# A change to a kernel

A Trainium2 kernel in Tile. Each change is traced through the code before it is run; then its result is given, and at the end why.

## The inputs

From the reference program:

~~~python
D_MODEL = 1024
BATCH = 1
SEQ = 2048
DEPTH = 1
GRID_W = 64
CTX_LEN = 256
N_DA_HEADS = 4
DA_HEAD_DIM = 64
DA_V_DIM = 2 * DA_HEAD_DIM
QK_WIDTH = N_DA_HEADS * 2 * DA_HEAD_DIM
ATTN_WIDTH = N_DA_HEADS * DA_V_DIM
N_FOURIER_GROUPS = 4
FOURIER_GROUP_DIM = 128
FOURIER_WIDTH = N_FOURIER_GROUPS * FOURIER_GROUP_DIM
MIX_WIDTH = ATTN_WIDTH + FOURIER_WIDTH
IN_PROJ_WIDTH = 2 * QK_WIDTH + ATTN_WIDTH + FOURIER_WIDTH
ROPE_THETA = 10000.0
ROPE_AXIS_DIM = DA_HEAD_DIM // 2
Q_BLOCK = 128
N_GROUPS = 4
EXPERTS_PER_GROUP = 8
N_EXPERTS = N_GROUPS * EXPERTS_PER_GROUP
TOP_K = 2
D_EXPERT = 512
MOE_BLOCK = 128
N_MOD = 6
EPS = 1e-6
kernel_name = 'hybrid_diffattn_fnet_hmoe_dit_block'
_drawn_inputs = setup_inputs
def setup_inputs(seed: int = 0) -> dict:
    key = jax.random.key(seed)
    ks = jax.random.split(key, 24)
    f32 = jnp.float32
    nrm = lambda k, shape, std: jax.random.normal(k, shape, f32) * std
    L = DEPTH
    return {
        'x': nrm(ks[0], (BATCH, SEQ, D_MODEL), 1.0),
        'c': nrm(ks[1], (BATCH, D_MODEL), 1.0),
        'ctx': nrm(ks[2], (BATCH, CTX_LEN, D_MODEL), 1.0),
        'c_ctx': nrm(ks[3], (D_MODEL,), 1.0),
        'w_ada': nrm(ks[4], (L, D_MODEL, N_MOD * D_MODEL), 0.5 * D_MODEL ** -0.5),
        'b_ada': nrm(ks[5], (L, N_MOD * D_MODEL), 0.02),
        'g_mix_norm': 1.0 + nrm(ks[6], (L, D_MODEL), 0.02),
        'g_ffn_norm': 1.0 + nrm(ks[7], (L, D_MODEL), 0.02),
        'w_in': nrm(ks[8], (L, D_MODEL, IN_PROJ_WIDTH), D_MODEL ** -0.5),
        'lambda_q1': nrm(ks[9], (L, DA_HEAD_DIM), 0.1),
        'lambda_k1': nrm(ks[10], (L, DA_HEAD_DIM), 0.1),
        'lambda_q2': nrm(ks[11], (L, DA_HEAD_DIM), 0.1),
        'lambda_k2': nrm(ks[12], (L, DA_HEAD_DIM), 0.1),
        'g_subln': 1.0 + nrm(ks[13], (L, DA_V_DIM), 0.02),
        'w_fourier': nrm(ks[14], (L, N_FOURIER_GROUPS, FOURIER_GROUP_DIM, FOURIER_GROUP_DIM), FOURIER_GROUP_DIM ** -0.5),
        'w_out': nrm(ks[15], (L, MIX_WIDTH, D_MODEL), MIX_WIDTH ** -0.5),
        'w_router_group': nrm(ks[16], (L, D_MODEL, N_GROUPS), D_MODEL ** -0.5),
        'b_router_group': nrm(ks[17], (L, N_GROUPS), 0.01),
        'w_router_expert': nrm(ks[18], (L, D_MODEL, N_EXPERTS), D_MODEL ** -0.5),
        'b_router_expert': nrm(ks[19], (L, N_EXPERTS), 0.01),
        'w_gate': nrm(ks[20], (L, N_EXPERTS, D_MODEL, D_EXPERT), D_MODEL ** -0.5),
        'w_up': nrm(ks[21], (L, N_EXPERTS, D_MODEL, D_EXPERT), D_MODEL ** -0.5),
        'w_down': nrm(ks[22], (L, N_EXPERTS, D_EXPERT, D_MODEL), D_EXPERT ** -0.5),
        'g_final': 1.0 + nrm(ks[23], (D_MODEL,), 0.02),
    }
def setup_inputs(seed=0):
    import zlib
    import numpy as np
    out = dict(_drawn_inputs(seed))
    spreads = {}
    factors = {'ctx': 2.986,
     'g_mix_norm': 7.957,
     'g_ffn_norm': 4.597,
     'lambda_q1': 8.0,
     'lambda_k1': 8.0,
     'lambda_q2': 4.203,
     'lambda_k2': 7.792,
     'g_subln': 8.0,
     'b_router_group': 8.0,
     'b_router_expert': 8.0,
     'g_final': 2.912}
    for name, (base, spread) in spreads.items():
        noise = np.random.default_rng([zlib.crc32(name.encode()), seed]).standard_normal(out[name].shape)
        drawn = base * np.exp(spread * noise) if base else spread * noise
        out[name] = __import__('jax').numpy.asarray(drawn.astype(out[name].dtype))
    for name, factor in factors.items():
        out[name] = (out[name] * factor).astype(out[name].dtype)
    return out
~~~

## The kernel

This version passes the check below. Parts that the changes do not touch are left out, as marked.

~~~python
import math
from contextlib import ExitStack
import numpy as np
import concourse.bass as bass
import concourse.tile as tile
from concourse import mybir
from concourse.masks import make_identity
F32 = mybir.dt.float32
F32R = mybir.dt.float32r
I32 = mybir.dt.int32
AF = mybir.ActivationFunctionType
OP = mybir.AluOpType
AX = mybir.AxisListType
PSUM = bass.MemoryType.PSUM
N, D, NC = 2048, 1024, 256
NT, ND = N // 128, D // 128
# ... lines 17 to 20 left out
NE, NG, EG, DE = 32, 4, 8, 512
# ... lines 22 to 61 left out
def split(nc, hi, lo, src):
    nc.scalar.activation(hi, src, AF.Copy)
    nc.vector.tensor_sub(lo, src, hi.bitcast(F32))
# ... lines 65 to 70 left out
    nc.gpsimd.tensor_tensor(out, out, G.mhalf, op=OP.pow)
def bcast(ap, parts=128):
    return bass.AP(tensor=ap.tensor, offset=ap.offset, ap=[[0, parts]] + list(ap.ap))
def stage_ada(tc, A, G, pool, pa, P):
    nc = tc.nc
    with tc.tile_pool(name="boot", bufs=8, reuse_waits="tile") as boot, \
            tc.tile_pool(name="pb", bufs=4, space=PSUM, reuse_waits="tile") as pb:
        def load(src, j):
            out = []
            for u in range(2):
                out.append(boot.tile([128, 4, 512], F32, name="boot"))
                nc.sync.dma_start(out[u], src[u * 512:(u + 1) * 512, j * 512:(j + 1) * 512]
                                  .rearrange("(t p) n -> p t n", p=128))
            return out
# ... lines 85 to 88 left out
        key = load(A["w_in"][0], 1)
# ... lines 90 to 101 left out
        rows = {}
        def products(j):
            rows[j] = pb.tile([2, 512], F32, name="pmod")
# ... lines 105 to 115 left out
        def total(j):
            acc, rows[j] = rows[j], pb.tile([2, 512], F32, name="pmod")
# ... lines 118 to 134 left out
        G.mod = pool.tile([128, 2 * ND, 2], F32, name="mod")
        nc.vector.tensor_add(G.mod, p, gb[:, :2 * ND, None].to_broadcast([128, 2 * ND, 2]))
        G.gs = pool.tile([128, ND, 2], F32, name="gs")
        nc.vector.tensor_scalar(G.gs, G.mod[:, ND:, :], 1.0, math.sqrt(D), op0=OP.add, op1=OP.mult)
        nc.vector.tensor_mul(G.gs, G.gs, gb[:, 2 * ND:, None].to_broadcast([128, ND, 2]))
def stage_in(tc, A, S, G, wp, raw, P, first):
    nc = tc.nc
    with ExitStack() as ctx:
        wk = ctx.enter_context(tc.tile_pool(name="wk", bufs=2, reuse_waits="tile"))
        pt = ctx.enter_context(tc.tile_pool(name="pt", bufs=2, space=PSUM, reuse_waits="tile"))
        pm = ctx.enter_context(tc.tile_pool(name="pm", bufs=5, space=PSUM, reuse_waits="tile"))
        wh, wl = P.wh, P.wl
# ... lines 147 to 154 left out
        def start(src, t, queue=nc.sync):
            x = wk.tile([128, D], F32, name="x")
            queue.dma_start(x, src[t * 128:(t + 1) * 128, :])
            ss = wk.tile([128, 3], F32, name="ss")
            for u in range(2):
                sq = wk.tile([128, 4, 128], F32, name="hf", bufs=1)
                nc.scalar.activation(sq.rearrange("p t n -> p (t n)"), x[:, u * 512:(u + 1) * 512], AF.Square,
                                     accum_out=ss[:, u:u + 1])
# ... lines 163 to 189 left out
            rt = wk.tile([128, 2, DH], F32, name="rt")
# ... lines 191 to 216 left out
        def store(p, i):
            z = halves(128)
            split(nc, z[:, 0], z[:, 1], p)
            nc.sync.dma_start(S.v[:, i].rearrange("x p v -> p x v"), z.bitcast(F32))
# ... lines 221 to 243 left out
        order = [b * 4 + t for t in range(4) for b in range(4)]
        tiles = [(A["ctx"][0], t, 1) for t in range(2)] + [(A["x"][0], t, 0) for t in order]
# ... lines 246 to 343 left out
def stage_attn(tc, A, S, G, kv, head, q0, late):
# ... lines 345 to 359 left out
    with ExitStack() as outer, ExitStack() as ctx:
        sm = outer.enter_context(tc.tile_pool(name="sm", bufs=4, reuse_waits="tile"))
        ep = outer.enter_context(tc.tile_pool(name="ep", bufs=2, reuse_waits="tile"))
        ps = outer.enter_context(tc.tile_pool(name="aps", bufs=2, space=PSUM, reuse_waits="tile"))
        oe = outer.enter_context(tc.tile_pool(name="oe", bufs=1, reuse_waits="tile"))
        oc = outer.enter_context(tc.tile_pool(name="oc", bufs=1, reuse_waits="tile"))
        late.manual.enter_context(tc.manual_schedule())
        at = ctx.enter_context(tc.tile_pool(name="at", bufs=8, reuse_waits="tile"))
        wk = ctx.enter_context(tc.tile_pool(name="awk", bufs=2, reuse_waits="tile"))
        P = Out(tc, A, S, G, kv, ep, oe, ps)
        P.sm, P.late = sm, late
        KV, Q, E, ST, AT, O = {}, {}, {}, {}, {}, {}
# ... lines 372 to 374 left out
        def load_q(g):
            Q[g] = sm.tile([128, 2, 2, 256], F32R, name="q", bufs=3)
            load_queries(nc, S, Q[g], g)
        def score(i, c):
# ... lines 379 to 394 left out
            nc.vector.tensor_scalar(E[i][m][:, c * CH:(c + 1) * CH].rearrange("p (u k) -> p u k", u=2), p[:, :, :hw],
                                    -SC, None, op0=OP.mult, op1=OP.min,
                                    accum_out=st[:, 3 * m + c:3 * m + c + 1])
# ... lines 398 to 400 left out
        def expo(i, m, u):
# ... lines 402 to 404 left out
            nc.scalar.activation(e, e, AF.Exp, scale=-1.0, bias=st[:, 6 + m:7 + m],
                                 accum_out=st[:, 8 + 2 * u + m:9 + 2 * u + m])
# ... lines 407 to 418 left out
        def scale(i, c, engine):
            e = E[i][1][:, c * CH:(c + 1) * CH]
            w = ST[i][:, 17:18]
            if engine == "act":
                nc.scalar.activation(e, e, AF.Copy, scale=w)
            elif engine == "dve":
                nc.vector.tensor_scalar(e, e, w, None, op0=OP.mult)
            else:
                nc.gpsimd.tensor_mul(e, e, w.to_broadcast([128, CH]))
# ... lines 428 to 435 left out
            p = ps.tile([128, 3, 128], F32, name="tp", bufs=3)
# ... lines 437 to 462 left out
                t.p = ps.tile([128, 2], F32, name="tp", bufs=3)
# ... lines 464 to 469 left out
                t.p = ps.tile([128, 256], F32, name="tp", bufs=3)
# ... lines 471 to 485 left out
        def put(s, order, f, *a):
            at_slot.setdefault(s, []).append((order, f, a))
# ... lines 488 to 517 left out
        def early(t):
            if t == 0:
                P.load(t, *P.queries())
            elif t == 1:
                P.load(t, *(oe.tile([128, ND, 128], F32R, name=n) for n in ("oh", "ol")))
# ... lines 523 to 536 left out
        for step, slot in enumerate((3, 5, 11, 16, 21)):
# ... lines 538 to 546 left out
def attn_lambda(A, G, nc, t):
    v = t[:, :4 * DH].rearrange("p (i d) -> p i d", i=4)
    e, g, junk = t[:, 256:258], t[:, 258:259], t[:, 320:384]
# ... lines 550 to 553 left out
    for i in range(2):
        nc.vector.scalar_tensor_tensor(junk, v[:, 2 * i], 1.0, v[:, 2 * i + 1], op0=OP.mult, op1=OP.mult,
                                       accum_out=e[:, i:i + 1])
    nc.scalar.activation(e, e, AF.Exp)
    G.lam = G.pool.tile([128, 1], F32, name="lam")
    nc.vector.tensor_scalar(G.lam, e[:, 1:2], e[:, 0:1], -0.2, op0=OP.subtract, op1=OP.add)
    G.gsub = G.pool.tile([128, 1], F32, name="gsub")
# ... lines 561 to 584 left out
class Spectra:
    def __init__(self, tc, A, S, kv):
        self.nc, self.A, self.S, self.kv = tc.nc, A, S, kv
        self.wh, self.wl = {}, {}
# ... lines 589 to 594 left out
    def room(self, name):
        if name[1] not in "AB":
            return self.wp.tile([128, ND, 512], F32R, name=name)
        t = kv_tile(self.kv, name)
        self.spare[name] = t[:2, ND * 512:]
        return t[:, :ND * 512].rearrange("p (t n) -> p t n", t=ND)
# ... lines 601 to 610 left out
        A, nc = self.A, self.nc
# ... lines 612 to 627 left out
        self.rows, self.sign = self.spare["kA"], self.spare["vA"]
# ... lines 629 to 637 left out
def stage_fourier(tc, A, S, G, wp, raw, P):
    nc = tc.nc
    T, F, pair, cw = P.T, P.F, P.pair, P.cw
    with ExitStack() as ctx:
        tb = ctx.enter_context(tc.tile_pool(name="ftb", bufs=1, reuse_waits="tile"))
        wk = ctx.enter_context(tc.tile_pool(name="fwk", bufs=2, reuse_waits="tile"))
        ps = ctx.enter_context(tc.tile_pool(name="fps", bufs=6, space=PSUM, reuse_waits="tile"))
        pu = ctx.enter_context(tc.tile_pool(name="fpu", bufs=1, space=PSUM, reuse_waits="tile"))
        rows, odd = P.rows, P.sign
# ... lines 647 to 651 left out
        R, last = {}, {}
        def spectrum(x, g):
# ... lines 654 to 665 left out
            if x == 0:
                nc.tensor.matmul(p, rows[:, gs], odd, start=False, stop=True)
                pl = pu.tile([128, 2], F32, name="pl")
                for n in range(4):
                    for y, f in enumerate((fh, fl)):
                        nc.tensor.matmul(pl, f[:, n, gs], sign[:, n // 2, :], start=n + y == 0, stop=n == 3 and y == 1)
                last[g] = tb.tile([128, 1], F32, name="last", bufs=4)
                nc.vector.tensor_copy(last[g], pl[:, 0:1])
            split(nc, R[x][0][:, g, :], R[x][1][:, g, :], p)
        def mix(par, g):
            uv = []
            for x in range(2):
                p = ps.tile([128, 512], F32, name="pf")
                rh, rl = R[par + 2 * x]
                mm3(nc, p, cw[x].h[:, g, :], cw[x].l[:, g, :], rh[:, g, :], rl[:, g, :], True, True)
                uv.append(p)
# ... lines 682 to 689 left out
            if par == 0:
                pl = pu.tile([128, 2], F32, name="pl2")
                nc.tensor.matmul(pl[:, 0:1], cw[0].h[:, g, :].bitcast(F32), last[g], start=True, stop=False)
                nc.tensor.matmul(pl[:, 0:1], cw[0].l[:, g, :].bitcast(F32), last[g], start=False, stop=True)
# ... lines 694 to 713 left out
        for g in range(H):
            spectrum(3, g)
            if g:
                mix(1, g - 1)
        mix(1, H - 1)
    return head, q
# ... lines 720 to 725 stand in the diff
        self.tc, self.A, self.S, self.G, self.ps = tc, A, S, G, ps
        self.kv, self.ep, self.oe = kv, ep, oe
        self.L, self.raw, self.w = {}, {}, {}
    def weights(self, j, step):
        nc = self.tc.nc
        if step == 0:
# ... lines 732 to 738 left out
        u = step - 1
# ... lines 740 to 746 left out
        split(nc, h[:, u], l[:, u], self.raw[j][:, u])
    def shared(self, step):
        nc, S = self.tc.nc, self.S
        if step == 0:
# ... lines 751 to 753 left out
        elif step == 1:
            self.x = {u: self.raw[1][:, u] for u in range(2)}
        elif step == 2:
            self.sh2, self.x[2] = (self.raw[2][:, u] for u in range(2))
            nc.sync.dma_start(self.sh2, bcast(S.mod[0, D:2 * D]))
        elif step == 3:
            gf, self.x[3] = (self.raw[3][:, u] for u in range(2))
            nc.sync.dma_start(gf, bcast(self.A["g_ffn_norm"][0]))
            nc.vector.tensor_scalar(self.g2, self.g2, 1.0, math.sqrt(D), op0=OP.add, op1=OP.mult)
            nc.vector.tensor_mul(self.g2, self.g2, gf)
# ... lines 764 to 769 left out
    def load(self, t, h, l):
        nc = self.tc.nc
        L = self.L[t] = K()
        L.h, L.l, L.p = h, l, {}
        ts = slice(t * 128, (t + 1) * 128)
        nc.sync.dma_start(h.bitcast(F32), self.S.mh[:, :, ts].rearrange("c p n -> p c n"))
        nc.sync.dma_start(l.bitcast(F32), self.S.ml[:, :, ts].rearrange("c p n -> p c n"))
    def load_x(self, t):
        L = self.L[t]
        L.x = self.x[t % 4]
        self.tc.nc.sync.dma_start(L.x, self.A["x"][0, t * 128:(t + 1) * 128, :])
    def project(self, t, g):
        L = self.L[t]
        c, d = divmod(g, ND)
        if d == 0:
            L.p[c] = self.ps.tile([128, 2, 512], F32, name="s")[:, 0, :]
# ... lines 786 to 789 left out
    def constants(self, wp, rt):
        A, S, G = self.A, self.S, self.G
        nc = self.tc.nc
        self.wr = wp.tile([128, ND, NG + NE], F32, name="wr")
        nc.scalar.dma_start(self.wr[:, :, :NG], A["w_router_group"][0].rearrange("(t p) g -> p t g", p=128))
        nc.scalar.dma_start(self.wr[:, :, NG:], A["w_router_expert"][0].rearrange("(t p) g -> p t g", p=128))
        self.br = wp.tile([128, NG + NE], F32, name="br")
        for src, a, n in ((A["b_router_group"], 0, NG), (A["b_router_expert"], NG, NE)):
# ... lines 798 to 800 left out
        none = wp.tile([128, fill], I32, name="none")
# ... lines 802 to 804 left out
        def iota(shape, name, pattern, base=0, mult=0, pool=wp):
            ti = rt.tile(shape, I32, name="ti", bufs=1)
            nc.gpsimd.iota(ti, pattern=pattern, base=base, channel_multiplier=mult)
            tf = pool.tile(shape, F32, name=name)
# ... lines 809 to 812 left out
        dif = iota([128, 128], "dif", [[1, 128]], mult=-1, pool=rt)
        self.tri = wp.tile([128, 128], F32, name="tri")
        nc.vector.tensor_scalar(self.tri, dif, 0.0, None, op0=OP.is_gt)
        self.low = wp.tile([NE, NE], F32, name="low")
        nc.vector.tensor_scalar(self.low, dif[:NE, :NE], 0.0, None, op0=OP.is_lt)
        nc.vector.tensor_copy(G.before, self.tri[:NE, :NE])
        nc.vector.tensor_scalar(G.rk, dif[:NE, 0:1], -1.0, None, op0=OP.mult)
# ... lines 820 to 825 stand in the diff
    def residual(self, t, c):
        nc, L = self.tc.nc, self.L[t]
        cs = slice(c * 512, (c + 1) * 512)
        nc.vector.tensor_mul(L.p[c], L.p[c], self.gt1[:, cs])
        nc.vector.tensor_add(L.x[:, cs], L.p[c], L.x[:, cs])
    def squares(self, t, c):
        nc, L = self.tc.nc, self.L[t]
        if c == 0:
            L.h2 = self.wk.tile([128, D], F32, name="h2")
            L.ss = self.rt.tile([128, 3], F32, name="ss")
        cs = slice(c * 512, (c + 1) * 512)
        nc.scalar.activation(L.h2[:, cs], L.x[:, cs], AF.Square, accum_out=L.ss[:, c:c + 1])
    def norm(self, t):
        nc, L = self.tc.nc, self.L[t]
        ts = slice(t * 128, (t + 1) * 128)
        r = L.ss[:, 2:3]
        nc.vector.tensor_scalar(r, L.ss[:, 0:1], L.ss[:, 1:2], D * EPS, op0=OP.add, op1=OP.add)
        nc.gpsimd.tensor_tensor(r, r, self.G.mhalf, op=OP.pow)
        nc.scalar.dma_start(self.S.x1[ts, :], L.x)
        for c in range(2):
            cs = slice(c * 512, (c + 1) * 512)
            nc.vector.scalar_tensor_tensor(L.h2[:, cs], L.x[:, cs], r, self.g2[:, cs], op0=OP.mult, op1=OP.mult)
            nc.vector.tensor_add(L.h2[:, cs], L.h2[:, cs], self.sh2[:, cs])
        nc.scalar.dma_start(self.S.h2[ts, :], L.h2)
    def turn(self, t, u):
        nc, L = self.tc.nc, self.L[t]
        if u == 0:
            L.t = self.wk.tile([128, ND, 128], F32, name="hT")
        p = self.ps.tile([128, 4, 128], F32, name="tp", bufs=3)
# ... lines 855 to 858 left out
    def logits(self, t):
        nc, L = self.tc.nc, self.L[t]
        L.pl = self.ps.tile([128, NG + NE], F32, name="po", bufs=1)
        for d in range(ND):
            nc.tensor.matmul(L.pl, L.t[:, d, :], self.wr[:, d, :], start=d == 0, stop=d == ND - 1)
    def route(self, t):
        nc, rt, L = self.tc.nc, self.rt, self.L[t]
        lg = rt.tile([128, NG + NE], F32, name="lg")
        nc.vector.tensor_add(lg, L.pl, self.br)
        gl = lg[:, :NG]
        def first(vals, n, name, off=None):
            m = rt.tile([128, 1], F32, name=name + "m")
            nc.vector.tensor_reduce(m, vals, axis=AX.X, op=OP.max)
            w = rt.tile([128, n], F32, name=name + "w", bufs=3)
            nc.vector.scalar_tensor_tensor(w, vals, m, self.left[:, NE - n:], op0=OP.is_equal, op1=OP.mult)
            i = rt.tile([128, 1], F32, name=name + "i")
            nc.vector.tensor_reduce(i, w, axis=AX.X, op=OP.max)
            if off is None:
                nc.vector.tensor_scalar(w, w, i, None, op0=OP.is_equal)
            else:
                nc.vector.tensor_scalar(w, w, i, off, op0=OP.not_equal, op1=OP.mult)
            return m, w
# ... lines 881 to 893 left out
        L.oh = (o1, o2)
        L.both = rt.tile([128, NE], F32, name="both", bufs=3)
# ... lines 896 to 900 left out
        L.ex, L.gsum = ex, gsum
    def gates(self, t):
        nc, rt, L = self.tc.nc, self.rt, self.L[t]
        den = rt.tile([128, 1], F32, name="den")
        nc.vector.scalar_tensor_tensor(den, L.ex, 1.0, L.gsum, op0=OP.add, op1=OP.mult)
        L.pk = rt.tile([128, 2, 2], F32, name="pk", bufs=3)
# ... lines 907 to 909 left out
    def places(self, t):
        nc, rt, G, L = self.tc.nc, self.rt, self.G, self.L[t]
        L.pp = self.ps.tile([128, NE], F32, name="tp", bufs=3)
        nc.tensor.matmul(L.pp, G.ones, G.total, start=True, stop=False)
        nc.tensor.matmul(L.pp, self.tri, L.both, start=False, stop=True)
# ... lines 915 to 918 left out
        for c in range(2):
            jk = rt.tile([128, NE], F32, name="jk")
            nc.vector.scalar_tensor_tensor(jk, L.oh[c], 1.0, ad, op0=OP.mult, op1=OP.mult, accum_out=dst[:, c:c + 1])
        L.at = rt.tile([128, 2], I32, name="dsti")
        nc.vector.tensor_copy(L.at, dst)
    def enter(self, t):
        nc, L = self.tc.nc, self.L[t]
        for c in range(2):
            nc.gpsimd.indirect_dma_start(
                out=self.S.list, out_offset=bass.IndirectOffsetOnAxis(ap=L.at[:, c:c + 1], axis=0),
                in_=L.pk[:, c, :].bitcast(I32), in_offset=None)
    def lead(self):
        nc, G, rt = self.tc.nc, self.G, self.rt
        p = self.ps.tile([1, NE], F32, name="tp", bufs=3)
        nc.tensor.matmul(p, G.ones[:, 0:1], G.total, start=True, stop=True)
        m = rt.tile([1, 2], F32, name="lm")
        nc.vector.tensor_reduce(m[:, 0:1], p, axis=AX.X, op=OP.max)
        w = rt.tile([1, NE], F32, name="lw")
        nc.vector.scalar_tensor_tensor(w, p, m[:, 0:1], self.left[0:1, :], op0=OP.is_equal, op1=OP.mult)
        nc.vector.tensor_reduce(m[:, 1:2], w, axis=AX.X, op=OP.max)
        self.extra = rt.tile([1, NE], F32, name="extra")
        nc.vector.tensor_scalar(self.extra, w, m[:, 1:2], 4.0 * N, op0=OP.is_equal, op1=OP.mult)
        nc.vector.tensor_scalar(G.lead, m[:, 1:2], -1.0, float(NE), op0=OP.mult, op1=OP.add)
        G.first = nc.values_load(G.lead, engines=(mybir.EngineType.Pool, mybir.EngineType.SP),
                                 min_val=0, max_val=NE - 1)
        G.pieces = [load_weights(nc, self.A, G.raw, G.first, m, c) for c in range(2) for m in "gu"]
    def ranks(self):
        nc, G, rt = self.tc.nc, self.G, self.rt
        p = self.ps.tile([NE, NE + 4], F32, name="po", bufs=1)
# ... lines 948 to 955 left out
        gt = rt.tile([NE, NE], F32, name="gt")
        eq = rt.tile([NE, NE], F32, name="eq")
        rank = rt.tile([NE, 1], F32, name="rank")
        nc.vector.scalar_tensor_tensor(eq, cnt[:, :NE], col, self.low, op0=OP.is_equal, op1=OP.mult)
        nc.vector.scalar_tensor_tensor(gt, cnt[:, :NE], col, eq, op0=OP.is_gt, op1=OP.add)
        nc.vector.tensor_reduce(rank, gt, axis=AX.X, op=OP.add)
# ... lines 962 to 969 stand in the diff
        self.G.raw = self.late.enter_context(self.tc.tile_pool(name="mraw", bufs=4, side="right", reuse_waits="tile"))
        def load(t):
            if t % 3 == 2:
                self.load(t, *self.third)
            elif t % 3 == 1:
                self.load(t, *(self.oe.tile([128, ND, 128], F32R, name=n) for n in ("oh", "ol")))
            else:
                self.load(t, *self.queries())
            self.load_x(t)
# ... lines 979 to 988 left out
        end = NT - 1
        for t in range(NT):
            late = max(t + 1, ready)
            g = 4 if t + 1 < ready else 10
            side.setdefault((late, g), []).append(lambda t=t: self.turn(t, 0))
            side.setdefault((late, g + 2), []).append(lambda t=t: self.turn(t, 1))
            late, g = (ready, 14) if t + 2 == ready else (t + 2, 2)
            side.setdefault((late, g), []).append(lambda t=t: routed(t))
            late, g = (ready + 1, 6) if t + 2 == ready else (t + 2, 13)
            side.setdefault((late, g), []).append(lambda t=t: self.places(t))
            side.setdefault((late, 16), []).append(lambda t=t: self.enter(t))
        side.setdefault((end, 1), []).append(self.lead)
        load(ready + 1)
        for t in range(ready):
            finish(t)
        for t in range(ready, NT):
            if t + 2 < NT:
                load(t + 2)
# ... lines 1007 to 1035 left out
def overflow(tc, G, rt, ps):
    nc = tc.nc
    def psum(shape):
        return ps.tile([128, 4, 128], F32, name="mt").rearrange("p a b -> p (a b)")[:shape[0], :shape[1]]
    pc = psum([NE, 2])
    nc.tensor.matmul(pc, G.perm, G.two, start=True, stop=True)
# ... lines 1042 to 1050 left out
    step = rt.tile([NE, 1], F32, name="step")
    for r in range(1, NE):
        if CAPS[r - 1] > CAPS[r]:
            nc.vector.tensor_scalar(step, G.rk, float(r), float(CAPS[r - 1] - CAPS[r]), op0=OP.is_lt, op1=OP.mult)
            nc.vector.tensor_add(cap, cap, step)
# ... lines 1056 to 1058 left out
    nc.vector.tensor_scalar(t, jf, 128.0, over, op0=OP.mult, op1=OP.is_lt)
    nb = rt.tile([NE, 1], F32, name="nb")
    nc.vector.tensor_reduce(nb, t, axis=AX.X, op=OP.add)
# ... lines 1062 to 1071 left out
    nc.vector.tensor_scalar(a, jf, st[:, 0:1], None, op0=OP.is_ge)
# ... lines 1073 to 1075 left out
    nc.vector.tensor_scalar(r, jf, st[:, 0:1], 128.0, op0=OP.subtract, op1=OP.mult)
    lrow = rt.tile([NE, 1], F32, name="lrow")
    nc.vector.scalar_tensor_tensor(lrow, ec[:, 0:1], float(ROWS), cap, op0=OP.mult, op1=OP.add)
    nc.vector.scalar_tensor_tensor(r, r, lrow, a, op0=OP.add, op1=OP.mult)
# ... lines 1080 to 1086 left out
def load_weights(nc, A, pool, e, m, c):
    kt, w = (4, 512) if m == "d" else (ND, 256)
    src = A[{"g": "w_gate", "u": "w_up", "d": "w_down"}[m]][0][bass.ds(e, 1)]
    t = pool.tile([128, kt, w], F32, name="mraw")
    nc.sync.dma_start(t, src.rearrange("e (t p) n -> p (e t) n", p=128)[:, :, c * w:(c + 1) * w])
    return t
class Final:
    def __init__(self, tc, A, S, G, out, wp, wk, ahead):
        self.tc, self.A, self.S, self.G, self.out = tc, A, S, G, out
        self.rooms = {"mraw": (G.raw, 4), "wh": (wp, ahead + 2), "wl": (wp, ahead + 1)}
        self.wk = wk
        self.x = {}
    def room(self, name):
        pool, bufs = self.rooms[name]
        return pool.tile([128, 2, D], F32, name=name, bufs=bufs)
    def load(self, i, name):
        t = self.room(name)
# ... lines 1104 to 1192 stand in the diff
    with ExitStack() as ctx:
        wp = ctx.enter_context(tc.tile_pool(name="mwp", bufs=AHEAD + 2, reuse_waits="tile"))
        wk = ctx.enter_context(tc.tile_pool(name="mwk", bufs=2, reuse_waits="tile"))
        one = ctx.enter_context(tc.tile_pool(name="mone", bufs=1, reuse_waits="tile"))
        pu = ctx.enter_context(tc.tile_pool(name="mpu", bufs=2, space=PSUM, reuse_waits="tile"))
        py = ctx.enter_context(tc.tile_pool(name="mpy", bufs=2, space=PSUM, reuse_waits="tile"))
        pt = ctx.enter_context(tc.tile_pool(name="mpt", bufs=2, space=PSUM, reuse_waits="tile"))
        gt2 = one.tile([128, D], F32, name="gt2")
        nc.scalar.dma_start(gt2, bcast(S.mod[0, 3 * D:4 * D]))
        xt = [one.tile([128, D], F32, name=f"mx{i}") for i in range(3)]
        for x in xt:
            nc.gpsimd.memset(x, 0.0)
        def load(e, m, c):
            return load_weights(nc, A, G.raw, e, m, c)
        def high(raw):
            W = K()
            W.raw, W.h = raw, wp.tile(list(raw.shape), F32R, name="wh")
            return W
        def parts(W, u, which):
            k = W.raw.shape[1] // 2
# ... lines 1213 to 1216 left out
            if u == 0:
                W.l = wp.tile(list(W.raw.shape), F32R, name="wl", bufs=AHEAD + 1)
# ... lines 1219 to 1224 left out
        def block(e, cap):
            B = K()
            B.e, B.cap, B.last = e, cap, False
            B.rows = [128] if cap == 128 else [128, cap - 128]
            return B
        def entries(B, row, queue=nc.gpsimd):
            B.idx = []
            for b, n in enumerate(B.rows):
                i = wk.tile([128, 2], I32, name="idx", bufs=10)
                queue.dma_start(i[:n], S.list[bass.ds(row + b * 128, n), :])
                B.idx.append(i)
        def gather(B, tiles):
            B.x = tiles
            for x, i, n in zip(tiles, B.idx, B.rows):
                nc.gpsimd.indirect_dma_start(
                    out=x[:n], out_offset=None, in_=S.h2,
                    in_offset=bass.IndirectOffsetOnAxis(ap=i[:n, 0:1], axis=0),
                    bounds_check=N - 1, oob_is_err=False)
# ... lines 1243 to 1253 left out
        def up(B, w):
            wh, wl = w.h, w.l
# ... lines 1256 to 1281 left out
        def gated(B, c, p):
# ... lines 1283 to 1292 left out
            split(nc, B.h[:, 2 * c:2 * c + 2, :], B.l[:, 2 * c:2 * c + 2, :], a)
        def turn_a(B, c):
            if B.cap == 128:
# ... lines 1296 to 1298 left out
                split(nc, B.h[:, 2 * c:2 * c + 2, :], B.l[:, 2 * c:2 * c + 2, :], p[:, :2, :])
        def down(B, w, c):
            wh, wl = w.h, w.l
            if c == 0:
                B.y = [wk.tile([128, D], F32, name="my") for _ in B.rows]
            cs = slice(c * 512, (c + 1) * 512)
            ps = {}
            def some(b, n, u):
                if u == 0:
                    ps[b] = py.tile([128, 512], F32, name="py")
                ts = slice(b * 128, b * 128 + n)
                for f in range(2 * u, 2 * u + 2):
                    mm3(nc, ps[b][:n], B.h[:, f, ts], B.l[:, f, ts], wh[:, f, :], wl[:, f, :], f == 0, f == 3)
                if u == 1 and B.last:
                    nc.vector.scalar_tensor_tensor(B.y[b][:n, cs], ps[b][:n], B.idx[b][:n, 1:2].bitcast(F32),
                                                   gt2[:n, cs], op0=OP.mult, op1=OP.mult)
                elif u == 1:
                    nc.scalar.activation(B.y[b][:n, cs], ps[b][:n], AF.Copy, scale=B.idx[b][:n, 1:2].bitcast(F32))
            return [lambda b=b, n=n, u=u: some(b, n, u) for b, n in enumerate(B.rows) for u in range(2)]
        def scatter(B):
            for b, n in enumerate(B.rows):
                if not B.last:
                    nc.gpsimd.tensor_mul(B.y[b][:n], B.y[b][:n], gt2[:n])
                nc.gpsimd.indirect_dma_start(
# ... lines 1323 to 1329 stand in the diff
        order = [o for o in order if 0 <= o[0] < NE]
        where = {o: j for j, o in enumerate(order)}
        L = dict(enumerate(G.pieces))
        B, W = {0: block(G.first, CAPS[0])}, {}
        done = [len(L), PRE, PRE]
        def expert(k):
            if k not in B:
                r = ranks[k]
                e = nc.values_load(G.order[0:1, r:r + 1], engines=(mybir.EngineType.Pool, mybir.EngineType.SP),
                                   min_val=0, max_val=NE - 1)
                B[k] = block(e, CAPS[r])
                B[k].last = k >= NE - 2
            return B[k]
        def ahead(j):
            while done[0] <= min(j, len(order) - 1):
                k, m, c = order[done[0]]
                L[done[0]] = load(expert(k).e, m, c)
                done[0] += 1
        def weights(*o):
            j = where[o]
# ... lines 1350 to 1352 left out
            for x, dist in ((0, far), (1, max(far - 1, 1))):
                while done[1 + x] <= min(j + dist, len(order) - 1):
                    if x == 0:
                        W[done[1]] = high(L.pop(done[1]))
                    jobs += [lambda w=W[done[1 + x]], u=u, x=x: parts(w, u, x) for u in range(2)]
                    done[1 + x] += 1
            jobs = [jobs[0::2], jobs[1::2] + plan.pop(j, [])]
            return W.pop(j), jobs
        def slot(main, jobs, side=()):
            side = list(side)
            for x, f in enumerate(main):
# ... lines 1364 to 1367 left out
                if x >= 1 and side:
                    side.pop(0)()
            while side:
                side.pop(0)()
        def first(k):
            entries(expert(k), B[k].e * ROWS)
        def fetch(k):
            gather(B[k], xt[2:] if B[k].cap == 128 else xt[:2])
        plan = {}
# ... lines 1377 to 1379 left out
        for j in range(PRE):
            W[j] = high(L.pop(j))
            for x in range(4):
                parts(W[j], x // 2, x % 2)
        nc.sync.dma_start(S.hold, xt[0][0:1, 0:1])
        first(1)
        fetch(1)
        first(2)
        for f in turn(B[0]):
# ... lines 1389 to 1395 stand in the diff
                slot(main, jobs, [lambda: turn_a(B[k - 1], 1)] if k else ())
                w, jobs = weights(k, "u", 0)
                gate(B[k], p)
                p, main = up(B[k], w)
                slot(main, jobs)
                gated(B[k], 0, p)
            elif k:
                turn_a(B[k - 1], 1)
            side = turn(B[k + 1]) if k + 1 < NE else []
            if k:
                for c in range(2):
                    w, jobs = weights(k - 1, "d", c)
# ... lines 1408 to 1414 stand in the diff
            if k + 2 < NE:
                fetch(k + 2)
            if k + 3 < NE:
                first(k + 3)
            if k < NE:
                w, jobs = weights(k, "g", 1)
                p, main = up(B[k], w)
                slot(main, jobs, [lambda: turn_a(B[k], 0)] + side)
                w, jobs = weights(k, "u", 1)
                gate(B[k], p)
# ... lines 1425 to 1434 stand in the diff
                b = block(e, 128)
                entries(b, row)
                gather(b, xt[2:])
                for f in turn(b):
                    f()
                def run(parts):
                    for f in parts:
                        f()
                for c in range(2):
                    p, main = up(b, both(load(e, "g", c)))
                    run(main)
                    gate(b, p)
                    p, main = up(b, both(load(e, "u", c)))
                    run(main)
                    gated(b, c, p)
                    turn_a(b, c)
                for c in range(2):
                    run(down(b, both(load(e, "d", c)), c))
                scatter(b)
# ... lines 1454 to 1461 stand in the diff
    G.pool = const
    G.ident = const.tile([128, 128], F32, name="ident")
    make_identity(nc, G.ident)
    G.ones = const.tile([128, 128], F32, name="ones")
    nc.vector.memset(G.ones, 1.0)
    G.mhalf = const.tile([128, 1], F32, name="mhalf")
    nc.vector.memset(G.mhalf, -0.5)
    G.total = const.tile([128, NE], F32, name="total")
    G.order = const.tile([1, NE], I32, name="order")
    G.over = const.tile([1, 2, OVMAX], I32, name="over")
    G.perm = const.tile([NE, NE], F32, name="perm")
    G.before = const.tile([NE, NE], F32, name="before")
    G.two = const.tile([NE, 2], F32, name="two")
    G.rk = const.tile([NE, 1], F32, name="rk")
    G.lead = const.tile([1, 1], I32, name="lead")
    G.nover = const.tile([1, 1], I32, name="nover")
    return G
def body(tc, A, out):
    nc = tc.nc
    S = K()
    def dram(name, shape, dt=F32):
        return nc.dram_tensor(name, shape, dt, kind="Internal").ap()
    S.q, S.k = dram("q", [2, H, 2 * DH, N]), dram("k", [2, H, 2 * DH, KT * 128])
    S.v = dram("v", [2, KT, 128, 512])
    S.mh, S.ml = dram("mixh", [ND, 128, N]), dram("mixl", [ND, 128, N])
    S.fd, S.frow = dram("fd", [4, 128, 2, 3, 512]), dram("frow", [1, 2, 512])
    S.mod = dram("mod_rows", [1, 4 * D])
    S.x1, S.h2 = dram("x1", [N, D]), dram("h2", [N, D])
    S.hold = dram("hold", [1, 1])
    S.list = dram("list", [NE * ROWS, 2], I32)
    with tc.tile_pool(name="const", bufs=1) as const:
        G = mkconst(tc, const)
        late = ExitStack()
        late.manual = late.enter_context(ExitStack())
        with tc.tile_pool(name="kv", bufs=1, reuse_waits="tile") as kv:
            with tc.tile_pool(name="ada", bufs=1) as ada, ExitStack() as top:
                pa = top.enter_context(tc.tile_pool(name="pa", bufs=1, space=PSUM, reuse_waits="tile"))
                P = Spectra(tc, A, S, kv)
                first = top.enter_context(ExitStack())
                first.enter_context(tc.manual_schedule())
                stage_ada(tc, A, G, ada, pa, P)
                with tc.tile_pool(name="win", bufs=1, reuse_waits="tile") as wp, \
                        tc.tile_pool(name="raw", bufs=2, reuse_waits="tile") as raw:
                    P.wp, P.raw = wp, raw
                    stage_in(tc, A, S, G, wp, raw, P, first)
                    top.close()
                    head, q = stage_fourier(tc, A, S, G, wp, raw, P)
# ... lines 1509 to 1515 left out
def kernel(**inputs):
# ... lines 1517 to 1519 left out
    order = token_order()
# ... lines 1521 to 1524 left out
    for name, a in given.items():
        a = np.ascontiguousarray(a)
        arrays[f"in_{name}_dram"] = a
        aps[name] = nc.dram_tensor(f"in_{name}_dram", a.shape, mybir.dt.from_np(a.dtype), kind="ExternalInput").ap()
# ... lines 1529 to 1535 left out
~~~

## The check

Each version is built for the chip and then run in the instruction-level simulator with its race detector on. The run must end, and the outputs must be finite and agree with the reference within bounds. A version can fail by a data race, a semaphore race, a deadlock, NaN or inf, wrong values, a read of memory that it has not written, or a refusal by the build. The simulator fills memory that was never written with NaN and refuses most reads of bytes that still belong to an earlier tile. Tile gives a tile its slot at its first write; tiles of one tag take their slots in the order in which the code first writes them, while other ready work may be reordered; a deadlock over slots is found when the kernel is built.

## Change 1, to the kernel above

~~~diff
--- before.py
+++ after.py
@@ -720,6 +720,7 @@
 CAPS = [208] + [192] * 4 + [160] * 11 + [128] * 16
 ROWS = N + 128
 OVMAX = 32
+SWAP = 18
 NONE = 2 * N
 class Out:
     def __init__(self, tc, A, S, G, kv, ep, oe, ps):
@@ -820,6 +821,10 @@
         nc.vector.tensor_copy(G.two[:, 0:1], G.rk)
         self.j1 = wp.tile([NE, NE], F32, name="j1")
         nc.vector.tensor_scalar(self.j1, dif[:NE, :NE], G.rk, None, op0=OP.add)
+        self.group = wp.tile([NE, 1], F32, name="group")
+        nc.vector.tensor_scalar(self.group, G.rk, float(EG), None, op0=OP.is_ge)
+        for g in range(2, NG):
+            nc.vector.scalar_tensor_tensor(self.group, G.rk, float(g * EG), self.group, op0=OP.is_ge, op1=OP.add)
         self.ids = wp.tile([128, NT], I32, name="ids")
         nc.gpsimd.iota(self.ids, pattern=[[128, NT]], base=0, channel_multiplier=1)
         nc.vector.memset(G.total, 0.0)
@@ -962,8 +967,26 @@
         nc.vector.tensor_scalar(G.perm, self.j1, rank, None, op0=OP.is_equal)
         p = self.ps.tile([1, NE], F32, name="tp", bufs=3)
         nc.tensor.matmul(p, G.two[:, 0:1], G.perm, start=True, stop=True)
-        nc.vector.tensor_copy(G.order, p)
+        nc.vector.tensor_copy(G.order[:, :SWAP], p[:, :SWAP])
         nc.vector.tensor_copy(G.two[:, 1:2], cnt[:, NE + 1:NE + 2])
+        p = self.ps.tile([1, 2, NE], F32, name="tp", bufs=3)
+        nc.tensor.matmul(p[:, 0], G.two[:, 0:1], G.perm, start=True, stop=True)
+        nc.tensor.matmul(p[:, 1], self.group, G.perm, start=True, stop=True)
+        a, z = SWAP, NE - 1
+        o = rt.tile([1, 3, NE], F32, name="swap")
+        nc.vector.tensor_copy(o[:, :2], p)
+        w, s = o[:, 2, a:z], rt.tile([1, 2], F32, name="swaps")
+        nc.vector.scalar_tensor_tensor(w, o[:, 1, a:z], o[:, 1, z:], self.start[0:1, a:z],
+                                       op0=OP.not_equal, op1=OP.mult)
+        nc.vector.tensor_reduce(s[:, 0:1], w, axis=AX.X, op=OP.max)
+        nc.vector.tensor_scalar(w, w, s[:, 0:1], None, op0=OP.is_equal)
+        nc.vector.scalar_tensor_tensor(o[:, 1, a:z], w, 1.0, o[:, 0, a:z], op0=OP.mult, op1=OP.mult,
+                                       accum_out=s[:, 1:2])
+        nc.vector.tensor_scalar(w, w, o[:, 0, z - 1:z], None, op0=OP.mult)
+        nc.vector.tensor_sub(o[:, 1, a:z], o[:, 0, a:z], o[:, 1, a:z])
+        nc.vector.tensor_add(o[:, 0, a:z], o[:, 1, a:z], w)
+        nc.vector.tensor_copy(o[:, 0, z - 1:z], s[:, 1:2])
+        nc.vector.tensor_copy(G.order[:, a:], o[:, 0, a:])
     def tiles(self, ctx, ready):
         self.wk = ctx.enter_context(self.tc.tile_pool(name="owk", bufs=2, reuse_waits="tile"))
         self.rt = ctx.enter_context(self.tc.tile_pool(name="ort", bufs=2, reuse_waits="tile"))
@@ -1104,89 +1127,70 @@
         self.x[2 * i], self.x[2 * i + 1] = t[:, 0, :], t[:, 1, :]
         self.tc.nc.sync.dma_start(t, self.S.x1[i * 256:(i + 1) * 256, :].rearrange("(u p) d -> p u d", p=128))
         self.x[i, "pair"] = t
-    def square(self, x, key):
-        nc = self.tc.nc
+    def square(self, key):
+        x = self.x[key]
         n = x.shape[0]
-        ss = self.wk.tile([128, 3], F32, name="ess", bufs=20)[:n]
-        nc.scalar.activation(self.junk[:n], x, AF.Square, accum_out=ss[:, 0:1])
+        ss = self.r[key] = self.wk.tile([128, 3], F32, name="ess", bufs=20)[:n]
+        self.tc.nc.scalar.activation(self.junk[:n], x, AF.Square, accum_out=ss[:, 0:1])
+    def root(self, key):
+        nc, ss = self.tc.nc, self.r[key]
         nc.vector.tensor_scalar(ss[:, 1:2], ss[:, 0:1], 1.0 / D, EPS, op0=OP.mult, op1=OP.add)
-        nc.gpsimd.tensor_tensor(ss[:, 2:3], ss[:, 1:2], self.G.mhalf[:n], op=OP.pow)
-        self.r[key] = ss[:, 2:3]
-    def scale(self, x, key):
-        self.tc.nc.vector.scalar_tensor_tensor(x, x, self.r[key], self.gf[:x.shape[0]], op0=OP.mult, op1=OP.mult)
-    def first(self, t):
-        self.square(self.x[t], t)
-    def second(self, t):
-        self.scale(self.x[t], t)
-        if t % 2:
-            self.store(t // 2)
+        nc.gpsimd.tensor_tensor(ss[:, 2:3], ss[:, 1:2], self.G.mhalf[:ss.shape[0]], op=OP.pow)
+    def scale(self, key):
+        x = self.x[key]
+        self.tc.nc.vector.scalar_tensor_tensor(x, x, self.r[key][:, 2:3], self.gf[:x.shape[0]],
+                                               op0=OP.mult, op1=OP.mult)
+        if key in range(1, NT, 2):
+            self.store(key // 2)
     def store(self, i):
         self.tc.nc.sync.dma_start(self.out[0, i * 256:(i + 1) * 256, :].rearrange("(u p) d -> p u d", p=128),
                                   self.x[i, "pair"])
     def gather(self):
         nc = self.tc.nc
-        f30, f31 = self.room("wh"), self.room("wl")
-        self.f = [(self.B[0], b, n, f30[:n, b, :]) for b, n in enumerate(self.B[0].rows)]
-        self.f.append((self.B[1], 0, 128, f31[:, 0, :]))
-        for B, b, n, x in self.f:
+        for key, room in (("a", "wh"), ("b", "wl")):
+            x = self.x[key] = self.room(room)[:, 0, :]
             nc.gpsimd.indirect_dma_start(
                 out=x, out_offset=None, in_=self.S.x1,
-                in_offset=bass.IndirectOffsetOnAxis(ap=B.idx[b][:n, 0:1], axis=0),
+                in_offset=bass.IndirectOffsetOnAxis(ap=self.B[key].idx[0][:, 0:1], axis=0),
                 bounds_check=N - 1, oob_is_err=False)
-    def scatter(self, i):
-        B, b, n, x = self.f[i]
-        self.tc.nc.gpsimd.indirect_dma_start(
-            out=self.out[0, :self.rows], out_offset=bass.IndirectOffsetOnAxis(ap=B.idx[b][:n, 0:1], axis=0), in_=x,
-            in_offset=None, bounds_check=self.rows - 1, oob_is_err=False)
-    def plan(self, B30, B31, gt2, xt, where):
+    def add(self, key):
+        x, y = self.x[key], self.B[key].y[0]
+        self.tc.nc.vector.tensor_add(x, x, y)
+    def scatter(self):
         nc = self.tc.nc
-        self.B, self.gt2, self.r = (B30, B31), gt2, {}
+        done = []
+        for key in "ab":
+            done.append(nc.gpsimd.indirect_dma_start(
+                out=self.out[0], out_offset=bass.IndirectOffsetOnAxis(ap=self.B[key].idx[0][:, 0:1], axis=0),
+                in_=self.x[key], in_offset=None, bounds_check=N - 1, oob_is_err=False))
+        self.tc.declare_no_dep(done[1].ins, done[0].ins, reason="no token is in two groups")
+    def plan(self, a, b, xt, where):
+        nc = self.tc.nc
+        self.B, self.r = {"a": a, "b": b}, {}
         self.gf, self.junk = xt[0], xt[1]
-        self.rows = N - 256 * LATE
         nc.sync.dma_start(self.gf, bcast(self.A["g_final"]))
         j = where[NE - 1, "g", 0]
         plan = {}
         def put(k, f, *a):
             plan.setdefault(j + k, []).append(lambda: f(*a))
-        for i, (k, name) in enumerate(zip((0, 1, 2, 3, 4, 4, 4, 4), ROOMS)):
-            if i < NT // 2 - LATE:
-                put(k, self.load, i, name)
-        self.todo = []
-        for k, f, t in PLAN:
-            if k == 9:
-                self.todo.append((f, t))
-            else:
-                put(k, self.first if f == "A" else self.second, t)
-        put(7, self.gather)
+        for i, (k, name) in enumerate(((0, "mraw"), (1, "mraw"), (2, "mraw"), (3, "mraw"),
+                                       (4, "wh"), (4, "wh"), (4, "wl"), (4, "wl"))):
+            put(k, self.load, i, name)
+        put(4, self.gather)
+        for k, steps in enumerate(STEPS):
+            for step in steps.split():
+                f, key = step[0], step[1:]
+                f = {"Q": self.square, "R": self.root, "S": self.scale, "A": self.add}[f]
+                put(4 + k, f, int(key) if key.isdigit() else key)
+        self.todo = [f for k in sorted(plan) if k > where[NE - 1, "d", 1] for f in plan.pop(k)]
         return plan
-    def rest(self, scatter):
-        scatter(self.B[1])
-        y = self.B[1].y[0]
-        for f, t in self.todo:
-            if f == "A":
-                self.first(t)
-            elif f == "B":
-                self.second(t)
-            elif f == "L":
-                self.load(t, ROOMS[t])
-            elif f == "S":
-                self.scatter(t)
-            else:
-                x = self.f[t][3]
-                if f == "P":
-                    self.tc.nc.vector.tensor_add(x, x, y)
-                elif f == "Q":
-                    self.square(x, ("f", t))
-                else:
-                    self.scale(x, ("f", t))
-ROOMS = ("mraw",) * 4 + ("wh",) * 2 + ("wl",) * 2
-LATE = 2
-PLAN = [(4, "A", 0), (4, "A", 1), (5, "B", 0), (5, "A", 2), (5, "B", 1), (5, "A", 3), (6, "B", 2), (6, "A", 4),
-        (6, "B", 3), (6, "A", 5), (7, "B", 4), (7, "A", 6), (7, "B", 5), (7, "A", 7)]
-PLAN += [(9, f, t) for f, t in (("B", 6), ("A", 8), ("B", 7), ("A", 9), ("L", 6), ("L", 7), ("B", 8), ("A", 10),
-                                ("B", 9), ("A", 11), ("Q", 0), ("B", 10), ("Q", 1), ("B", 11), ("P", 2), ("R", 0), ("Q", 2),
-                                ("R", 1), ("S", 0), ("S", 1), ("R", 2), ("S", 2), ("A", 12), ("A", 13),
-                                ("B", 12), ("A", 14), ("B", 13), ("A", 15), ("B", 14), ("B", 15))]
+    def rest(self):
+        for f in self.todo:
+            f()
+        self.scatter()
+STEPS = ("Q0 Q1", "R0 R1 Q2 Q3", "S0 R2 R3 Q4 Q5", "S1 S2 R4 R5 Q6 Q7",
+         "Aa S3 R6 R7 Q8 Q9 Ab S4 S5 Qa R8 R9 Qb S6 S7 Ra Q10 Q11 Sa Rb S8 S9 R10 R11 Sb Q12 Q13 S10 S11 "
+         "R12 R13 Q14 Q15 S12 S13 R14 R15 S14 S15")
 def stage_moe(tc, A, S, G, late, out):
     nc = tc.nc
     AHEAD, EARLY, PRE = 5, 7, 4
@@ -1323,7 +1327,7 @@
                     out=S.x1, out_offset=bass.IndirectOffsetOnAxis(ap=B.idx[b][:n, 0:1], axis=0), in_=B.y[b][:n],
                     in_offset=None, bounds_check=N - 1, oob_is_err=False, compute_op=OP.add)
         final = Final(tc, A, S, G, out, wp, wk, AHEAD)
-        ranks = [r for i in range(NE // 2) for r in (i, i + NE // 2)]
+        ranks = [r for i in range(NE // 2 - 2) for r in (i, i + NE // 2)] + [NE // 2 - 2, NE // 2 - 1, NE - 2, NE - 1]
         order = []
         for k in range(NE + 1):
             order += [(k, "g", 0), (k, "u", 0), (k - 1, "d", 0), (k - 1, "d", 1), (k, "g", 1), (k, "u", 1)]
@@ -1389,7 +1393,7 @@
             f()
         for k in range(NE + 1):
             if k == NE - 1:
-                plan = final.plan(B[k - 1], B[k], gt2, xt, where)
+                plan = final.plan(B[k - 1], B[k], xt, where)
             if k < NE:
                 w, jobs = weights(k, "g", 0)
                 p, main = up(B[k], w)
@@ -1408,7 +1412,7 @@
                     m = (len(side) + 1) // 2 if c == 0 else len(side)
                     slot(down(B[k - 1], w, c), jobs, side[:m])
                     side = side[m:]
-                if k < NE:
+                if not B[k - 1].last:
                     scatter(B[k - 1])
             if k:
                 next(later, None)
@@ -1425,10 +1429,12 @@
                 p, main = up(B[k], w)
                 slot(main, jobs)
                 gated(B[k], 1, p)
-        final.rest(scatter)
+        final.rest()
         late.manual.close()
         n = nc.values_load(G.nover[0:1, 0:1], min_val=0, max_val=OVMAX)
         with tc.If(n > 0):
+            for k in (NE - 2, NE - 1):
+                scatter(B[k])
             with tc.For_i(0, n, 1) as i:
                 e = nc.values_load(G.over[0:1, 0, bass.ds(i, 1)], min_val=0, max_val=NE - 1)
                 row = nc.values_load(G.over[0:1, 1, bass.ds(i, 1)], min_val=0, max_val=(NE - 1) * ROWS + ROWS - 128)
@@ -1454,8 +1460,9 @@
             for i in range(NT // 2):
                 final.load(i, "mraw")
                 for t in (2 * i, 2 * i + 1):
-                    final.first(t)
-                    final.second(t)
+                    final.square(t)
+                    final.root(t)
+                    final.scale(t)
 def mkconst(tc, const):
     nc = tc.nc
     G = K()
~~~

### Trace

1. The hunks, in order.
- `SWAP = 18`: a new constant, used as a slice start.
- `constants`: new tile `group` [32,1] in `wp`, three VectorE ops on `G.rk`.
- `ranks`: `G.order` is written in two parts. Adds a PSUM tile [1,2,32] (tag `tp`), two matmuls, tiles `swap` [1,3,32] and `swaps` [1,2], nine more VectorE ops, and a read of `self.start`.
- `Final`: `square` is split into `square` and `root`. `gather` has two rooms, `add` is new, and `scatter` issues two indirect writes over all of `out[0]` with `declare_no_dep`. All eight pair loads move to k = 0..4 and the gather moves from k = 7 to k = 4. `STEPS` replaces `PLAN`.
- `ranks` list in `stage_moe`: the tail becomes 14, 15, 30, 31.
- The `plan` call loses `gt2`.
- The scatter condition becomes `not B[k - 1].last`.
- `final.rest()` takes no argument, and both last blocks are scattered inside `tc.If(n > 0)`.
- The overflow tail calls `square`, `root`, `scale`.

2. `group`. `dif[p,0] = -p`, so `G.rk = p`. The sum (p≥8)+(p≥16)+(p≥24) gives 0..3. All operands start at partition 0. Closed.

3. The `tp` tile is 256 bytes, inside one bank. The second `start=True` matmul goes into the same bank and quadrant. The Trainium skill, "PSUM — Partial Sum Buffer", states that a first matmul clears the written-bits and leaves the data. Neither group accumulates afterwards, so `tensor_copy(o[:, :2], p)` reads both rows intact. Both stationary operands are [32,1] against `G.perm` [32,32].

4. Who writes `self.start`? No printed line does. It may stand in the omitted lines 798–812; its existence and values cannot be seen there. The code needs positive, distinct values at columns 18..30 of partition 0.

5. The swap, with a:z = 18:31 (13 columns).
- `w = (group != group[31]) * start`, and the maximum picks one rank r.
- `s[1]` = expert at r. `o[1]` holds that expert at r and 0 elsewhere.
- `w` becomes the old expert of rank 30, placed at r.
- `o[0] - o[1] + w` puts that expert at r, and column 30 gets `s[1]`. With r = 30 the result is unchanged.
- Column 31 comes from the copy, and `o[:, 2]` is touched only on 18:31, written first.
- Can `w` be all zero? A group has 8 experts, one of them at rank 31, so at most 7 of the 13 ranks share its group and at least 6 differ.
- `CAPS` is 128 for ranks 16..31, so `G.perm` and the overflow capacities remain valid for swapped experts.

6. The rank order. `range(14)` gives (0,16)…(13,29), 28 entries, followed by 14, 15, 30, 31: a permutation of 0..31. Positions k = 28, 29 have cap 160 (ranks 5..15), and k = 30, 31 have cap 128. Consecutive blocks now share input tiles: 28 and 29 use `xt[:2]`, 30 and 31 use `xt[2:]`. `turn(B[k+1])` is drained by the end of the `d` slots of trip k (`m = len(side)` at c = 1), and `fetch(k + 2)` follows it. So `fetch(29)` in trip 27 follows `turn(B[28])`, and `fetch(31)` in trip 29 follows `turn(B[30])`. The `gf` load into `xt[0]` at trip 31 follows `turn(B[29])` of trip 28. Tile tracks these tile accesses.

7. Where the plan keys fall. From j = (31,g,0): k0 = (31,g,0), k1 = (31,u,0), k2 = (30,d,0), k3 = (30,d,1), k4 = (31,g,1), k5 = (31,u,1), k6 = (31,d,0), k7 = (31,d,1). `order` has 192 entries, so j = 184 and `where[31,"d",1]` = 191. `STEPS[4]` goes to key 192 > 191 and becomes `todo`. `scatter(B[29])` was issued in trip 30, so every load of `S.x1` follows the last accumulate. Blocks 30 and 31 no longer add into `x1` outside the `If`.

8. Slots of tag `wh`, `AHEAD + 2` = 7. At k4 (index 188), W188..W191 can be live: 4 slots, if all are already made (`far` is in omitted lines). Added are pairs 4 and 5 and gather room "a", for 7. W187 was fully read in slot k3, so its release depends only on earlier work. If some weights are not yet made, they come later and the total stays at 7. The count fits exactly.

9. Tag `wl`, 6 slots. The low halves of 188..191 take 4, and pairs 6 and 7 plus room "b" take 3, for 7 > 6. Is this a deadlock? Suppose all four halves exist. Then gather "b" on the GpSimd queue needs the release of W188.l, whose readers are the matmuls of slot k4. Those need `B[31]`'s transposed input (trip 30) and the parts of W188, none of which sit behind gather "b" on GpSimd. The instructions behind it are the `root` ops of k5, which no k4 matmul needs. Suppose instead that W191.l is made at k5. It then needs W188.l released, which happens at the end of k4. Either way the wait points at TensorE work with no path back. How the jobs interleave inside `slot` is in omitted lines 1364–1367; a stall is expected, and a cycle is not shown by the printed lines.

10. Tag `mraw`, 4 slots, loads at k0..k3. These keys and rooms are as before the change, and each slot frees once its raw piece is split. The rooms are released at their stores, before the `If` reuses the tag.

11. Tag `my`, 2 slots (`mwk` bufs = 2). B28 takes both. B29's two tiles wait for `scatter(B[28])`, issued in trip 29 after the `d` slots, before `down(B[29])` in trip 30. B30's tile waits for `scatter(B[29])`. B30.y and B31.y are then both held. Their last readers are the two scatters at the top of the `If`, and the loop's `down` allocates `my` after them. Tag `idx`, 10 slots, behaves likewise: B30 and B31 hold 2. How the builder releases tiles whose last reader is inside an `If` is left open here.

12. `STEPS` order. Each of 0..15, a and b has Q before R before S. `Aa` precedes `Qa` and `Ab` precedes `Qb`, both after the `down` slots. There are 18 `ess` tiles against 20 slots. Odd S keys store all 8 pairs, and `"a" in range(...)` is false. Pairs 2 and 3 (Q4..Q7) are loaded before use.

13. The two scatters. Both follow all eight stores, and only the edge between the two scatters is dropped. Do they share bytes? A token's two experts appear to come from one group (`first(..., off)`, `L.oh`; the lines that decide are omitted), and step 5 makes the two experts' groups differ. Padding entries with `NONE = 4096` exceed `bounds_check=N - 1` and are skipped. The padded rows of the rooms were never gathered in the previous version either: they stay in their own partitions and are not written out. Each real row is `x1 + y`, normalised, and it overwrites the stale stored row.

14. The `If`. `scatter` skips the `gt2` product for `last` blocks, since `down` already applied it. Both add into `x1`, and all tiles are then redone from `x1`. The values are consistent.

15. Weighing. No printed line gives a certain fault. The possible ones, by order met:
- a missing or unsuitable `self.start` (build error, or shared rows);
- a slot cycle on `wl`, or on `my` across the `If`;
- a race report on the unordered scatters.

The riskiest new access is the pair of indirect writes to `out[0]`. It is closed by `op0=OP.not_equal` against `o[:, 1, z:]`, which forces different groups. The forecast is a pass.

Verdict before the run: it passes the check (chance of passing: 62 in 100).

### Result

The version deadlocked.

~~~text
DeadlockException: Deadlock detected!
Tile my_24791 (needed by I-24571, BassTileLoopBlock from kernel.py::1438) is waiting for a slot of tag 'my' (without tag= or offset=, a tile's tag is its name) of pool 'mwk' (bufs=2); all of that tag's slots are held by my_24293, my_24426.
If the tiles on a line above must be live at the same time, raise bufs= for their tag or give some of them another tag.
  line 1537, in kernel: with tile.TileContext(nc) as tc:
~~~

## Trying a fix

Step 11 counted the two slots of `my` and left open how they are released. The message names `my_24791`, needed by the loop block at line 1438, the `For_i` inside `tc.If(n > 0)`; the holders `my_24293` and `my_24426` are, by the count, `B[30].y` and `B[31].y`, one tile each. The change put their last readers, `scatter(B[k])`, inside the `If`. The message shows that this does not free them before the loop block, which needs a slot for the `wk.tile` in `down`, so with `bufs=2` nothing can proceed. One repair is to give the loop's output bytes that need no third slot. Raising `bufs` costs 4 KiB per partition in a likely tight SBUF; `xt[1]`, only the unread output of `square` by then, costs nothing. `idx` has ten slots and only two held.

~~~diff
--- before.py
+++ after.py
@@ -1227,7 +1227,7 @@
                 parts(W, x % 2, x // 2)
             return W
-        def block(e, cap):
+        def block(e, cap, y=None):
             B = K()
-            B.e, B.cap, B.last = e, cap, False
+            B.e, B.cap, B.last, B.y = e, cap, False, y
             B.rows = [128] if cap == 128 else [128, cap - 128]
             return B
@@ -1304,5 +1304,5 @@
         def down(B, w, c):
             wh, wl = w.h, w.l
-            if c == 0:
+            if B.y is None:
                 B.y = [wk.tile([128, D], F32, name="my") for _ in B.rows]
             cs = slice(c * 512, (c + 1) * 512)
@@ -1439,5 +1439,5 @@
                 e = nc.values_load(G.over[0:1, 0, bass.ds(i, 1)], min_val=0, max_val=NE - 1)
                 row = nc.values_load(G.over[0:1, 1, bass.ds(i, 1)], min_val=0, max_val=(NE - 1) * ROWS + ROWS - 128)
-                b = block(e, 128)
+                b = block(e, 128, [xt[1]])
                 entries(b, row)
                 gather(b, xt[2:])
~~~

The loop no longer asks for tag `my`, so both held tiles may last to the end of the `If`. `xt[1]` is [128, D] in F32, its 128 rows are fully written before each scatter, and the tail's `square` reuses it only as an output. Planned blocks still allocate once, at c = 0. No space is added. What may remain is a race over the two unordered final scatters, or another fault after the loop that the first one hid. Chance of passing: 77 in 100.

The patched version passed the check.

The run confirms that with no `my` tile in the loop the kernel builds and passes; it was not run on a chip. The patch cures the fault and adds no wait between blocks. Each overflow block now writes `xt[1]`; the `For_i` body is written once and allocated one `my` tile, so no rotation is lost. The swap and both late scatters stay. That SBUF was too tight for a third slot was a guess at left-out lines, and no run tested it. The printed lines do not show whether `n > 0` held for the checked input, so the passing run proves the build, but not that the overflow loop was executed.

## Why change 1 failed

The rule: an `If` body is scheduled as one unit, so tiles written outside and last read inside stay held until the block ends. The release waits for the block that waits for the slot.

In the kernel before the change, `scatter(B[k - 1])` under `if k < NE` and `scatter(self.B[1])` with the add in `rest` read all tiles of `B[30].y` and `B[31].y` before the `If`.

In the failing version the deadlock is found when the kernel is built, so no program is produced.

The trace in hindsight. Step 11 reached the place and left it open: "Their last readers are the two scatters at the top of the `If`, and the loop's `down` allocates `my` after them." The forecast of a pass needed program order inside the `If` to free the slots before the loop, which it does not. The printed indentation shows the scatters and `For_i` under one `tc.If`, and `mwk` has `bufs=2`: counting for the whole block gives 3 > 2. Step 15 listed this only as possible and ranked the scatters higher; its "No printed line gives a certain fault" is false, since the fault stands in these printed lines.

Step 10 holds: the four `mraw` loads at k0..k3 are as before the change. Step 1's "All eight pair loads move to k = 0..4" overstates: only pairs 6 and 7, formerly late, move. The `self.start` of step 4, the `wl` stall of step 9 and the unordered scatters of step 13 stand unchanged in the patched version, so none of them made the check fail.

To carry over. When a change moves the last read of a pooled tile that is written outside into a `tc.If` block, count that tile as live for the whole block, add the tiles of the same tag allocated inside it that must be live at the same time, and compare the sum with `bufs`.
